# A change to a kernel

A Trainium2 kernel in raw Bass. Each change is traced through the code before it is run; then its result is given, and at the end why.

## The inputs

From the reference program:

~~~python
D_MODEL = 1024
BATCH = 1
SEQ = 1024
DEPTH = 1
DEC_BATCH = 8
DEC_SEQ = 4
PAST_LEN = 256
PAGE_SIZE = 128
W_MIX = D_MODEL
W_A = W_MIX // 4
H_A = 4
DH_A = W_A // H_A
SB_QBLOCK = 128
SB_BIAS_INIT = -6.0
W_B = W_MIX // 4
G_B = 4
DG_B = W_B // G_B
GMLP_CHUNK = 128
W_C = W_MIX // 4
G_C = 4
DG_C = W_C // G_C
POOL_WINDOWS = (2, 4, 8, 16)
POOL_BUF = max(POOL_WINDOWS) - 1
W_D = W_MIX - W_A - W_B - W_C
H_D = 4
DK_D = W_D // H_D
DV_D = W_D // H_D
CONV_K = 4
DELTA_CHUNK = 64
N_MEM = 256
XA_HEADS = 4
XA_DH = D_MODEL // XA_HEADS
N_EXPERTS = 16
N_GROUPS = 4
EXPERTS_PER_GROUP = N_EXPERTS // N_GROUPS
TOP_K = 2
D_EXPERT = 256
ALPHA = (2 * DEPTH) ** 0.25
INIT_BETA = (8 * DEPTH) ** -0.25
LN_EPS = 1e-5
IN_SPLITS = (W_A, W_A, W_A, W_B, W_B, W_C, 3 * W_D, W_D, H_D, H_D)
N_IN = sum(IN_SPLITS)
kernel_name = 'hybrid_sb_gmlp_pool_gdn_moe_step'
~~~

The reference program's inputs, by name, type and shape:

~~~text
x_prompt: float32 [1, 1024, 1024]
x_sample: float32 [8, 4, 1024]
cache_sb_k: float32 [1, 20, 128, 4, 64]
cache_sb_v: float32 [1, 20, 128, 4, 64]
state_pool: float32 [1, 8, 15, 256]
state_conv: float32 [1, 8, 3, 768]
state_delta: float32 [1, 8, 4, 64, 64]
cache_mem_k: float32 [1, 8, 256, 4, 256]
cache_mem_v: float32 [1, 8, 256, 4, 256]
page_table: int32 [8, 2]
mem_prompt: float32 [1, 256, 1024]
ln0_g: float32 [1024]
ln0_b: float32 [1024]
w_in: float32 [1, 1024, 2568]
sb_bias: float32 [1, 4]
gmlp_ln_g: float32 [1, 4, 64]
gmlp_ln_b: float32 [1, 4, 64]
gmlp_ws: float32 [1, 4, 128, 128]
gmlp_bs: float32 [1, 4, 128]
pool_w: float32 [1, 4, 64, 64]
pool_gamma: float32 [1, 256]
conv_w: float32 [1, 4, 768]
dn_a_log: float32 [1, 4]
dn_dt_bias: float32 [1, 4]
dn_norm_g: float32 [1, 64]
w_out: float32 [1, 1024, 1024]
ln1_g: float32 [1, 1024]
ln1_b: float32 [1, 1024]
xa_wq: float32 [1, 1024, 1024]
xa_wk: float32 [1, 1024, 1024]
xa_wv: float32 [1, 1024, 1024]
xa_wo: float32 [1, 1024, 1024]
ln2_g: float32 [1, 1024]
ln2_b: float32 [1, 1024]
w_router: float32 [1024, 16]
router_bias: float32 [16]
ex_wg: float32 [1, 16, 1024, 256]
ex_wu: float32 [1, 16, 1024, 256]
ex_wd: float32 [1, 16, 256, 1024]
ln3_g: float32 [1, 1024]
ln3_b: float32 [1, 1024]
~~~

## The kernel

This version passes the check below. Parts that the changes do not touch are left out, as marked.

~~~python
from contextlib import ExitStack
import numpy as np
import concourse.bass as bass
from concourse import mybir
F32 = mybir.dt.float32
I32 = mybir.dt.int32
R32 = mybir.dt.float32r
ALU = mybir.AluOpType
ACT = mybir.ActivationFunctionType
AX = mybir.AxisListType.X
P = 128
D = 1024
KC = D // P
SEQ = 1024
NT = SEQ // P
# ... lines 16 to 25 left out
CH = 64
# ... lines 27 to 39 left out
def const_blocks():
# ... lines 41 to 43 left out
    chunk = p // CH == f // CH
# ... lines 45 to 149 left out
    c.arena = ctx.enter_context(nc.sbuf_tensor("arena", [P, AR], F32))
# ... lines 151 to 538 left out
def stage_gate_and_pool(c):
    nc, T, O, K = c.nc, c.T, c.O, c.K
    c.place(start=c.scratch, wsT=HEADS * P, wsS=HEADS * NS, bsb=2 * P, bsbS=2 * NS, dT=2 * 256, mix=256, ws4=128)
# ... lines 542 to 547 left out
    dT = c.A("dT").rearrange("p (s n) -> p s n", s=2)
# ... lines 549 to 557 left out
    with nc.Block() as block:
# ... lines 559 to 566 left out
        def _(pe):
# ... lines 568 to 615 left out
            def pools(i):
# ... lines 617 to 620 left out
                for n in range(2):
                    last = nc.tensor.matmul(ps[7][:, n * P:n * P + r], pw[:, n, :], dT[:, i % 2, n * P:n * P + r],
# ... lines 623 to 659 left out
        def _(act):
            act.wait_ge(loaded, 16 * 10)
            for i in range(TILES):
# ... lines 663 to 666 left out
                nc.scalar.copy(dT[:, i % 2, :].rearrange("p (c s) -> p c s", c=2)[:, :, 0:r],
# ... lines 668 to 673 left out
def stage_stick_prompt(c):
# ... lines 675 to 694 left out
    with nc.Block() as block:
# ... lines 696 to 736 left out
        def _(pe):
# ... lines 738 to 760 left out
            def values(n):
# ... lines 762 to 768 left out
                for pair in range(2):
                    last = nc.tensor.matmul(ps[4 + qb % 2][:, pair * 256:(pair + 1) * 256],
                                            vtok[:, kb, pair * P:(pair + 1) * P],
                                            att[:, n % 2, 2 * pair:2 * pair + 2, :].rearrange("p h q -> p (h q)"),
                                            start=(kb == qb and pair == 0), stop=(kb == 0), skip_group_check=True)
# ... lines 774 to 853 left out
def stage_stick_sample(c):
# ... lines 855 to 872 left out
    with nc.Block() as block:
# ... lines 874 to 877 left out
        def _(pe):
# ... lines 879 to 893 left out
            for g in range(NPAGES):
                b, page = g // NPG, g % NPG
                pe.wait_ge(kT_ok, g // 2 + 1)
                for pair in range(2):
                    hh = slice(2 * pair, 2 * pair + 2)
                    last = nc.tensor.matmul(pages[:, page, hh, b, :], kTs[:, g, pair * P:(pair + 1) * P], qv[:, hh, b, :],
# ... lines 900 to 917 left out
            for pair in range(2):
                hh = slice(2 * pair, 2 * pair + 2)
                out = ps[0][:, pair * 64:(pair + 1) * 64]
                nc.tensor.matmul(out, vtok[0:NS, NT, pair * P:(pair + 1) * P], an[0:NS, hh, :].rearrange("p h q -> p (h q)"),
                                 start=(pair == 0), stop=False, skip_group_check=True)
                ov = out.rearrange("p (h b q) -> p h b q", h=2, b=DB)
                for g in range(NPAGES):
                    last = nc.tensor.matmul(ov[:, :, g // NPG, :], Vp[:, g, pair * P:(pair + 1) * P],
                                            att[:, g % NPG, hh, g // NPG, :], start=False, stop=(g == NPAGES - 1),
                                            skip_group_check=True)
# ... lines 928 to 1103 left out
def stage_delta(c):
    nc, T, O, K = c.nc, c.T, c.O, c.K
    kept = dict(u=256, wT=256, eg=256)
    c.place(start=0, dnorm=1, SQ=2 * TOK, S=2 * P, dS=2 * P, **{f"{k}{u}": n for u in range(2) for k, n in kept.items()})
    lane_sizes = dict(kvt=512, gcum=512, DL=512, DT=512, kz=512, qz=512, L=512, Lb=1024, X=512, Y=512, Pm=512,
                      vb=256, kbe=256, kg=512, qg=256, vz=512)
# ... lines 1110 to 1112 left out
    B = {k: [c.A(f"{k}{u}") for u in range(2)] for k in {**lane_sizes, **kept}}
# ... lines 1114 to 1116 left out
    S = c.A("S").rearrange("p (c n) -> p c n", c=2)
# ... lines 1118 to 1132 left out
    for grp in groups:
# ... lines 1134 to 1139 left out
    sx = {k: s("d_" + k) for k in ("zero", "kvt", "kvc", "gcum", "G", "dif", "ddve", "eg", "dexp", "dmask", "kz", "kk", "L",
                                   "intra", "X1", "Xt", "Y1", "Lb", "P", "Pc", "YX", "Y", "scaled", "uw", "uc", "qg",
                                   "vW", "vn", "o", "oc", "S", "dve", "act", "init", "sload", "swS", "swc", "swt",
                                   "svn", "svx", "so", "soc", "sdS", "sSn", "ost", "rs", "rss", "rrn", "rout", "zq", "hin")}
    dims = lambda i: (rows(i), (K("cum64"), K("low64")) if i < NT else (K("cum4", NS, NS), K("low4", NS, NS)))
    def bk(i, n):
        return ps[4 * (i % 2 if i < NT else 0) + n]
# ... lines 1147 to 1156 left out
    with nc.Block() as block:
        @block.gpsimd
        def _(pool):
            for nm in ("kz", "qz", "kg", "vz"):
                for u in range(2):
                    nc.gpsimd.memset(B[nm][u], 0.0).then_inc(sx["zero"], 1)
            nc.gpsimd.memset(c.A("S"), 0.0).then_inc(sx["zero"], 1)
# ... lines 1164 to 1186 left out
        def _(pe):
            pe.wait_ge(sx["zero"], 9)
            for gi, grp in enumerate(groups):
                for i in grp:
                    r = rows(i)
                    if gi >= 1:
                        pe.wait_ge(sx["uc"], 2 * (grp[0] - 1))
                        pe.wait_ge(sx["S"], 2 * grp[0])
                        pe.wait_ge(sx["oc"], 2 * grp[0])
                    for n in range(4):
                        last = nc.tensor.transpose(bk(i, 3)[0:r, n * P:(n + 1) * P], qkvT[:, 2 + n, tok(i)], K("ident"))
                    last.then_inc(sx["kvt"], 1)
                for i in grp:
                    r = rows(i)
                    pe.wait_ge(sx["gcum"], i + 1)
                    nc.tensor.matmul(bk(i, 0)[:, 0:4 * r], K("ones", r, P), B["gcum"][lane(i)][0:r, 0:4 * r],
                                     start=True, stop=True).then_inc(sx["G"], 1)
                for i in grp:
                    r = rows(i)
                    pe.wait_ge(sx["kz"], 4 * i + 4)
                    for n, nm in ((1, "kz"), (2, "qz")):
                        z = v4(B[nm][lane(i)], i)
                        for pair in range(2):
                            last = nc.tensor.matmul(bk(i, n)[0:r, pair * 2 * r:(pair + 1) * 2 * r], qkvT[:, 2 + pair, tok(i)],
                                                    z[:, 2 * pair:2 * pair + 2, :].rearrange("p h t -> p (h t)"),
                                                    start=True, stop=True)
                    last.then_inc(sx["kk"], 1)
                for i in grp:
                    r = rows(i)
                    pe.wait_ge(sx["X1"], i + 1)
                    pe.wait_ge(sx["eg"], 2 * i + 2)
                    X = v4(B["X"][lane(i)], i)
                    for hd in range(HEADS):
                        last = nc.tensor.transpose(bk(i, 0)[0:r, hd * r:(hd + 1) * r], X[0:r, hd, :], K("ident", r, r))
                    last.then_inc(sx["Xt"], 1)
                for l in range(len(LV[grp[0]])):
                    for i in grp:
                        r = rows(i)
                        pe.wait_ge(sx["Lb"], number[(i, l)])
                        if l == 0:
                            pe.wait_ge(sx["Y1"], i + 1)
                        else:
                            pe.wait_ge(sx["Y"], 2 * number[(i, l - 1)])
                        Lb = v4(B["Lb"][lane(i)].rearrange("p (s n) -> p s n", s=2)[:, l % 2, :], i)
                        Y = v4(B["Y"][lane(i)], i)
                        for hd in range(HEADS):
                            last = nc.tensor.matmul(bk(i, 0)[0:r, hd * r:(hd + 1) * r], Lb[0:r, hd, :], Y[0:r, hd, :],
                                                    start=True, stop=True)
                        last.then_inc(sx["P"], 1)
                    for i in grp:
                        r = rows(i)
                        pe.wait_ge(sx["Pc"], number[(i, l)])
                        X, Pm = v4(B["X"][lane(i)], i), v4(B["Pm"][lane(i)], i)
                        for hd in range(HEADS):
                            nc.tensor.matmul(bk(i, 1)[0:r, hd * r:(hd + 1) * r], X[0:r, hd, :], Pm[0:r, hd, :],
                                             start=True, stop=True)
                        for hd in range(HEADS):
                            last = nc.tensor.matmul(bk(i, 2)[0:r, hd * r:(hd + 1) * r], Pm[0:r, hd, :], X[0:r, hd, :],
                                                    start=True, stop=True)
                        last.then_inc(sx["YX"], 1)
                for i in grp:
                    r = rows(i)
                    pe.wait_ge(sx["scaled"], 4 * i + 4)
                    pe.wait_ge(sx["Y"], 2 * number[(i, len(LV[i]) - 1)])
                    Y = v4(B["Y"][lane(i)], i)
                    for hd in range(HEADS):
                        nc.tensor.matmul(bk(i, 3)[0:r, hd * DH:(hd + 1) * DH], Y[0:r, hd, :],
                                         B["vb"][lane(i)][0:r, hd * DH:(hd + 1) * DH], start=True, stop=True)
                    for hd in range(HEADS):
                        q = (hd % 2) * DH
                        last = nc.tensor.matmul(bk(i, 0)[q:q + DH, (hd // 2) * r:(hd // 2 + 1) * r],
                                                B["kbe"][lane(i)][0:r, hd * DH:(hd + 1) * DH], Y[0:r, hd, :],
                                                start=True, stop=True)
                    last.then_inc(sx["uw"], 1)
                if grp[0] < NT:
                    for i in grp:
                        u = lane(i)
                        pe.wait_ge(sx["uc"], 2 * i + 2)
                        pe.wait_ge(sx["qg"], i + 1)
                        wT, qg = v2(B["wT"][u], i), v2(B["qg"][u], i)
                        vz = V("vz", u)
                        dT = V("DT", u)
                        kg = B["kg"][u].rearrange("p (s n) -> p s n", s=2)
                        for cc in range(2):
                            e = 2 * i + cc
                            if e >= 1:
                                pe.wait_ge(sx["S"], e)
                            for pair in range(2):
                                last = nc.tensor.matmul(bk(i, 0)[:, pair * P:(pair + 1) * P], wT[:, pair, :], S[:, pair, :],
                                                        start=True, stop=True)
                            last.then_inc(sx["vW"], 1)
# ... lines 1278 to 1291 stand in the diff
                                    last = nc.tensor.matmul(bk(i, 2)[:, pair * P + hh * DH:pair * P + (hh + 1) * DH],
# ... lines 1293 to 1298 stand in the diff
                    pe.wait_ge(sx["qg"], i + 1)
                    pe.wait_ge(sx["sload"], 16 * DB * HEADS)
                    wT, qg = v2(B["wT"][0], i), v2(B["qg"][0], i)
                    for pair in range(2):
                        for b in range(DB):
                            t = slice(b * DS, (b + 1) * DS)
                            last = nc.tensor.matmul(ps[4][:, pair * NS + b * DS:pair * NS + (b + 1) * DS], SS[:, b, pair, :],
                                                    wT[:, pair, t], start=True, stop=True)
                    last.then_inc(sx["swS"], 1)
                    pe.wait_ge(sx["swc"], 1)
                    for pair in range(2):
                        last = nc.tensor.transpose(ps[5][0:NS, pair * P:(pair + 1) * P], wSs[:, pair, :], K("ident"))
                    last.then_inc(sx["swt"], 1)
                    pe.wait_ge(sx["svn"], 1)
                    vz, dT = V("vz", 0), v4(B["DT"][0], i)
                    for pair in range(2):
                        for hh in range(2):
                            hd = 2 * pair + hh
                            nc.tensor.matmul(ps[6][:, pair * NS:(pair + 1) * NS], vz[0:NS, hd, :], dT[0:NS, hd, :],
                                             start=(pair == 0 and hh == 0), stop=False, skip_group_check=True)
                        for b in range(DB):
                            t = slice(b * DS, (b + 1) * DS)
                            last = nc.tensor.matmul(ps[6][:, pair * NS + b * DS:pair * NS + (b + 1) * DS], SS[:, b, pair, :],
                                                    qg[:, pair, t], start=False, stop=(b == DB - 1), skip_group_check=True)
                    last.then_inc(sx["so"], 1)
                    for hd in range(HEADS):
                        bank = (7, 1, 2, 5)[hd]
                        pe.wait_ge(sx["svx"], hd + 1)
                        nc.tensor.matmul(ps[bank][:, :], B["kg"][0][0:NS, (hd // 2) * P:(hd // 2 + 1) * P],
                                         Vx[0:NS, hd].rearrange("p b n -> p (b n)"), start=True, stop=True).then_inc(sx["sdS"], 1)
            for n in range(2):
                pe.wait_ge(sx["rs"], n + 1)
                for g in range(GRP):
                    bank = ps[(0, 3, 4)[g]]
                    if n:
                        pe.wait_ge(sx["rrn"], g + 1)
                    nc.tensor.matmul(bank[:, 0:GT], K("blk64"), c.rsq[:, n, g * GT:(g + 1) * GT], start=True,
                                     stop=True).then_inc(sx["rss"], 1)
        @block.scalar
        def _(act):
            link = Chain(act, sx["act"])
            nc.scalar.preload_act_table_set(EXPLN)
            for gi, grp in enumerate(groups):
                for i in grp:
                    r = rows(i)
                    act.wait_ge(sx["kvt"], i + 1)
                    nc.scalar.copy(B["kvt"][lane(i)][0:r, :], bk(i, 3)[0:r, :]).then_inc(sx["kvc"], 1)
                for i in grp:
                    r, _ = dims(i)
                    act.wait_ge(sx["ddve"], 2 * i + 2)
                    G = v4(bk(i, 0), i)
                    eg = v2(B["eg"][lane(i)], i)
                    for half in range(2):
                        q = slice(half * DH, (half + 1) * DH)
                        nc.scalar.activation(eg[q], G[q, half:4:2, :], ACT.Exp).then_inc(sx["eg"], 1)
                    for nm, sc in (("DL", -1.0), ("DT", 1.0)):
                        a = v4(B[nm][lane(i)], i)[0:r]
                        nc.scalar.activation(a, a, ACT.Exp, scale=sc).then_inc(sx["dexp"], 1)
                for i in grp:
                    r = rows(i)
                    act.wait_ge(sx["Xt"], i + 1)
                    nc.scalar.copy(B["Y"][lane(i)][0:r, 0:4 * r], bk(i, 0)[0:r, 0:4 * r]).then_inc(sx["Y1"], 1)
                for l in range(len(LV[grp[0]])):
                    for i in grp:
                        r = rows(i)
                        act.wait_ge(sx["P"], number[(i, l)])
                        nc.scalar.copy(B["Pm"][lane(i)][0:r, 0:4 * r], bk(i, 0)[0:r, 0:4 * r]).then_inc(sx["Pc"], 1)
                for i in grp:
                    r = rows(i)
                    act.wait_ge(sx["uw"], i + 1)
                    nc.scalar.copy(B["u"][lane(i)][0:r, :], bk(i, 3)[0:r, 0:256]).then_inc(sx["uc"], 1)
                    nc.scalar.copy(B["wT"][lane(i)][:, 0:2 * r], bk(i, 0)[:, 0:2 * r]).then_inc(sx["uc"], 1)
                if grp[0] < NT:
                    for i in grp:
                        for cc in range(2):
                            act.wait_ge(sx["o"], 2 * i + cc + 1)
                            nc.scalar.copy(odT[:, :, i * P + cc * CH:i * P + (cc + 1) * CH],
                                           bk(i, 1)[:, 0:P].rearrange("p (c t) -> p c t", c=2)).then_inc(sx["oc"], 1)
                else:
                    act.wait_ge(sx["swS"], 1)
                    nc.scalar.copy(wSs, ps[4][:, 0:2 * NS].rearrange("p (c t) -> p c t", c=2)).then_inc(sx["swc"], 1)
                    act.wait_ge(sx["so"], 1)
                    nc.scalar.copy(odT[:, :, SEQ:TOK], ps[6][:, 0:2 * NS].rearrange("p (c t) -> p c t", c=2)).then_inc(sx["oc"], 1)
            act.wait_ge(sx["oc"], 2 * NT + 1)
            for n in range(2):
                nc.scalar.activation(c.rsq[:, n, :], odT[:, n, :], ACT.Square).then_inc(sx["rs"], 1)
            for n in range(2):
                for g in range(GRP):
                    act.wait_ge(sx["rss"], GRP * n + g + 1)
                    t = c.rrn[:, n, g * GT:(g + 1) * GT]
                    link(nc.scalar.activation(t, ps[(0, 3, 4)[g]][:, 0:GT], ACT.Ln, bias=c.eps6, scale=1.0 / DH))
                    nc.scalar.activation(t, t, ACT.Exp, scale=-0.5).then_inc(sx["rrn"], 1)
        @block.vector
        def _(dve):
            link = Chain(dve, sx["dve"])
            dve.wait_ge(sx["zero"], 9)
            for gi, grp in enumerate(groups):
                for i in grp:
# ... lines 1397 to 1403 stand in the diff
                    if i == NT:
                        for nm in ("kz", "qz"):
                            nc.vector.memset(B[nm][0], 0.0).then_inc(sx["zq"], 1)
                        dve.wait_ge(sx["zq"], 2)
                    for nm, ch in (("kz", 2), ("qz", 0)):
                        z = v4(B[nm][u], i)
                        for half in range(2):
                            q = slice(half * DH, (half + 1) * DH)
                            nc.vector.tensor_copy(z[q, half:4:2, :], qkvT[q, ch:ch + 2, tok(i)]).then_inc(sx["kz"], 1)
                for i in grp:
                    r = rows(i)
                    u = lane(i)
                    dve.wait_ge(sx["G"], i + 1)
                    gcb = c.log_decay[0:r, i, :].unsqueeze(2).to_broadcast([r, HEADS, r])
                    d = v4(B["gcum"][u], i)[0:r]
                    nc.vector.tensor_tensor(d, v4(bk(i, 0), i)[0:r], gcb, ALU.subtract).then_inc(sx["dif"], 1)
                    dve.wait_ge(sx["dif"], i + 1)
                    nc.vector.tensor_scalar(v4(B["DL"][u], i)[0:r], d, 0.0, None, ALU.max).then_inc(sx["ddve"], 1)
                    nc.vector.tensor_scalar(v4(B["DT"][u], i)[0:r], d, 0.0, None, ALU.min).then_inc(sx["ddve"], 1)
                for i in grp:
                    r = rows(i)
                    u = lane(i)
                    dve.wait_ge(sx["kvc"], i + 1)
                    kv = B["kvt"][u].rearrange("p (q h d) -> p q h d", q=2, h=HEADS)
                    def by(col):
                        return col[0:r, i, :].unsqueeze(2).to_broadcast([r, HEADS, DH])
                    hd_view = lambda ap: ap.rearrange("p (h d) -> p h d", h=HEADS)
                    nc.vector.tensor_tensor(hd_view(B["vb"][u])[0:r], kv[0:r, 1], by(c.beta), ALU.mult).then_inc(sx["scaled"], 1)
                    nc.vector.tensor_tensor(hd_view(B["kbe"][u])[0:r], kv[0:r, 0], by(c.be), ALU.mult).then_inc(sx["scaled"], 1)
                    kg = B["kg"][u].rearrange("p (s h d) -> p s h d", s=2, h=HEADS)
                    if i < NT:
                        for cc in range(2):
                            q = slice(cc * CH, (cc + 1) * CH)
                            nc.vector.tensor_tensor(kg[q, cc], kv[q, 0], c.kgf[q, i, :].unsqueeze(2).to_broadcast([CH, HEADS, DH]),
                                                    ALU.mult).then_inc(sx["scaled"], 1)
                    else:
                        nc.vector.tensor_tensor(kg[0:r, 0], kv[0:r, 0], by(c.kgf), ALU.mult).then_inc(sx["scaled"], 2)
                    dve.wait_ge(sx["eg"], 2 * i + 2)
                    nc.vector.tensor_tensor(v2(B["qg"][u], i), qkvT[:, 0:2, tok(i)], v2(B["eg"][u], i), ALU.mult).then_inc(sx["qg"], 1)
                for i in grp:
                    r = rows(i)
                    u = lane(i)
                    dve.wait_ge(sx["kk"], i + 1)
                    dve.wait_ge(sx["dmask"], 2 * i + 2)
                    L, DL, X = (v4(B[nm][u], i)[0:r] for nm in ("L", "DL", "X"))
                    for hd in range(HEADS):
                        ins = nc.vector.scalar_tensor_tensor(L[:, hd, :], v4(bk(i, 1), i)[0:r, hd, :], c.beta[0:r, i, hd:hd + 1],
                                                             DL[:, hd, :], ALU.mult, ALU.mult)
                        link(ins) if hd < HEADS - 1 else ins.then_inc(sx["L"], 1)
                    dt = v4(B["DT"][u], i)[0:r]
                    nc.vector.tensor_tensor(dt, v4(bk(i, 2), i)[0:r], dt, ALU.mult).then_inc(sx["intra"], 1)
                    dve.wait_ge(sx["L"], i + 1)
                    link(nc.vector.tensor_tensor(X, L, K("lvl1", r, r).unsqueeze(1).to_broadcast([r, HEADS, r]), ALU.mult))
                    nc.vector.scalar_tensor_tensor(X, X, -1.0, K("ident", r, r).unsqueeze(1).to_broadcast([r, HEADS, r]),
                                                   ALU.mult, ALU.add).then_inc(sx["X1"], 1)
                for l in range(len(LV[grp[0]])):
                    for i in grp:
                        r = rows(i)
                        u = lane(i)
                        dve.wait_ge(sx["YX"], number[(i, l)])
                        Y, X = B["Y"][u][0:r, 0:4 * r], B["X"][u][0:r, 0:4 * r]
                        if l == 0:
                            dve.wait_ge(sx["Y1"], i + 1)
                            dve.wait_ge(sx["X1"], i + 1)
                        nc.vector.tensor_tensor(Y, Y, bk(i, 1)[0:r, 0:4 * r], ALU.subtract).then_inc(sx["Y"], 1)
                        nc.vector.tensor_tensor(X, X, bk(i, 2)[0:r, 0:4 * r], ALU.subtract).then_inc(sx["Y"], 1)
                        if l + 1 < len(LV[i]):
                            dve.wait_ge(sx["Y"], 2 * number[(i, l)])
                if grp[0] < NT:
                    for i in grp:
                        u = lane(i)
                        r = P
                        eg = v2(B["eg"][u], i)
                        dve.wait_ge(sx["uc"], 2 * i + 2)
                        for cc in range(2):
                            e = 2 * i + cc
                            q = slice(cc * CH, (cc + 1) * CH)
                            dve.wait_ge(sx["vW"], 2 * e + 1)
                            for pair in range(2):
                                for hh in range(2):
                                    hd = 2 * pair + hh
                                    nc.vector.tensor_tensor(V("vz", u)[q, hd, hh * DH:(hh + 1) * DH],
                                                            B["u"][u][q, hd * DH:(hd + 1) * DH],
                                                            bk(i, 0)[q, hd * DH:(hd + 1) * DH], ALU.subtract)\
                                        .then_inc(sx["vn"] if hd == 3 else sx["init"], 1)
                            dve.wait_ge(sx["vW"], 2 * e + 2)
                            link(nc.vector.tensor_tensor(dS, bk(i, 2)[:, 0:256].rearrange("p (c n) -> p c n", c=2),
                                                         K("blk64").unsqueeze(1).to_broadcast([P, 2, P]), ALU.mult))
                            for pair in range(2):
                                ins = nc.vector.scalar_tensor_tensor(S[:, pair, :], S[:, pair, :],
                                                                     eg[:, pair, cc * CH + CH - 1:cc * CH + CH], dS[:, pair, :],
                                                                     ALU.mult, ALU.add)
# ... lines 1496 to 1501 stand in the diff
                    dve.wait_ge(sx["swt"], 1)
                    dve.wait_ge(sx["uc"], 2 * i + 2)
                    for hd in range(HEADS):
                        hh = hd % 2
                        ins = nc.vector.tensor_tensor(V("vz", 0)[0:NS, hd, hh * DH:(hh + 1) * DH],
                                                      B["u"][0][0:NS, hd * DH:(hd + 1) * DH],
                                                      ps[5][0:NS, hd * DH:(hd + 1) * DH], ALU.subtract)
                        link(ins) if hd < 3 else ins.then_inc(sx["svn"], 1)
                    dve.wait_ge(sx["svn"], 1)
                    sel = K("blk4", NS, NS)[:, 0:NS:DS]
                    for hd in range(HEADS):
                        hh = hd % 2
                        vn = V("vz", 0)[0:NS, hd, hh * DH:(hh + 1) * DH].unsqueeze(1).to_broadcast([NS, DB, DH])
                        nc.vector.tensor_tensor(Vx[0:NS, hd], vn, sel.unsqueeze(2).to_broadcast([NS, DB, DH]),
                                                ALU.mult).then_inc(sx["svx"], 1)
                    eg = v2(B["eg"][0], i)
                    for hd in range(HEADS):
                        pair, hh = hd // 2, hd % 2
                        q = slice(hh * DH, (hh + 1) * DH)
                        gl = eg[q, pair, DS - 1:NS:DS].unsqueeze(2).to_broadcast([DH, DB, DH])
                        link(nc.vector.tensor_tensor(Sn[q, hd], SS[q, :, pair, q], gl, ALU.mult))
                        dve.wait_ge(sx["sdS"], hd + 1)
                        bank = (7, 1, 2, 5)[hd]
                        nc.vector.tensor_tensor(Sn[q, hd], ps[bank][q, :].rearrange("p (b n) -> p b n", b=DB), Sn[q, hd],
                                                ALU.add).then_inc(sx["ost"], 1)
            for n in range(2):
                for g in range(GRP):
                    t = slice(g * GT, (g + 1) * GT)
                    dve.wait_ge(sx["rrn"], GRP * n + g + 1)
                    link(nc.vector.scalar_tensor_tensor(odT[:, n, t], odT[:, n, t], c.A("dnorm")[:, 0:1], c.rrn[:, n, t],
                                                        ALU.mult, ALU.mult))
                    nc.vector.tensor_tensor(oT[:, 6 + n, t], odT[:, n, t], zT[:, n, t], ALU.mult).then_inc(sx["rout"], 1)
        @block.sync
        def _(sp):
            sp.dma_start(c.h[:, 0:NT, :], c.tokens_dram[0:SEQ, :].rearrange("(i p) d -> p i d", p=P)).then_inc(sx["hin"], 16)
            sp.dma_start(c.h[0:NS, NT, :], c.tokens_dram[SEQ:TOK, :]).then_inc(sx["hin"], 16)
            sp.wait_ge(sx["sSn"], 1)
            for hd in range(HEADS):
                q = slice((hd % 2) * DH, (hd % 2 + 1) * DH)
                for b in range(DB):
                    sp.dma_start(SS[q, b, hd // 2, q], T['state_delta'][0, b, hd]).then_inc(sx["sload"], 16)
            for hd in range(HEADS):
                q = slice((hd % 2) * DH, (hd % 2 + 1) * DH)
                sp.dma_start(O['delta_prompt'][0, 0, hd], S[q, hd // 2, q]).then_inc(sx["soc"], 16)
            for hd in range(HEADS):
                q = slice((hd % 2) * DH, (hd % 2 + 1) * DH)
                sp.wait_ge(sx["ost"], hd + 1)
                sp.dma_start(O['delta_sample'][0, :, hd].rearrange("b k v -> k b v"), Sn[q, hd]).then_inc(sx["soc"], 16)
            sp.wait_ge(sx["soc"], 16 * 2 * HEADS)
            sp.wait_ge(sx["hin"], 32)
def three_passes(nc, out, high, low, w_high, w_low, start, stop):
    nc.tensor.matmul(out, high, w_high, start=start, stop=False)
    nc.tensor.matmul(out, high, w_low, start=False, stop=False)
    return nc.tensor.matmul(out, low, w_high, start=False, stop=stop)
def stage_residual(c, tag, src, weight, gain, shift, split):
    nc, T, O, K = c.nc, c.T, c.O, c.K
    c.place(start=c.res_at, rw=KC * D, rwh=KC * D, rg=D, rb=D)
    c.place(start=c.split_at, sh=2 * D, sl=2 * D)
    wview = lambda x: x.rearrange("p (k n) -> p k n", k=KC)
    w, wh, wl = wview(c.A("rw")), wview(c.rounded(f"{tag}_w_high", "rwh")), wview(c.rounded(f"{tag}_w_low", "rw"))
    sview = lambda x: x.rearrange("p (s k t) -> p s k t", s=2, k=KC)
    sh, sl = sview(c.rounded(f"{tag}_s_high", "sh")), sview(c.rounded(f"{tag}_s_low", "sl"))
    g, b = c.A("rg"), c.A("rb")
    h, hT, ps = c.h, c.hT, c.ps
    s = lambda n: c.sem(f"{tag}_{n}")
    w_in = [s(f"w{n}") for n in range(4)]
    ln_in, prod, added, stats, rstd_ok, normed, turned, hT_ok, low_ok = (
        s("ln"), s("prod"), s("added"), s("stats"), s("rstd"), s("normed"), s("turned"), s("hT"), s("low"))
    wh_ok, wl_ok, sh_ok, sl_ok = s("wh"), s("wl"), s("sh"), s("sl")
    dve_chain, act_chain = s("dve"), s("act")
    wv = T[weight][0].rearrange("(k p) n -> p k n", p=P)
    def piece(x, n):
        q, kh = n // 2, n % 2
        return x[:, 4 * kh:4 * kh + 4, q * 512:(q + 1) * 512]
    def tile(i):
        return slice(i * P, i * P + rows(i))
    def bank4(q, r):
        return ps[4 + q][:, 0:4 * r].rearrange("p (k t) -> p k t", k=4)
    with nc.Block() as block:
        @block.sync
# ... lines 1582 to 2063 left out
            nc.tensor.matmul(ps[1][:, 0:TE], K("before"), c.A("mask"), start=True, stop=False)
# ... lines 2065 to 2361 left out
def stage_combine(c):
    nc, T, O = c.nc, c.T, c.O
    S = 6
    c.place(start=0, z=S * D, cg=D, cb=D)
    z = c.A("z").rearrange("p (s d) -> p s d", s=S)
# ... lines 2367 to 2369 left out
    z_in = [s(f"z{n}") for n in range(S)]
    ln_in, summed, stats, scaled, gained, normed, stored, dve_chain, act_chain = (
        s("ln"), s("summed"), s("stats"), s("scaled"), s("gained"), s("normed"), s("stored"), s("dve"), s("act"))
    with nc.Block() as block:
# ... lines 2374 to 2383 left out
        def _(gp):
            def gather(n):
                i, q = n // 2, n % 2
                if n >= S:
                    gp.wait_ge(summed, n - S + 1)
                r = rows(i)
                gp.indirect_dma_start(z[0:r, n % S, :], None, c.rows_dram.rearrange("s p d -> (s p) d"),
                                      bass.IndirectOffsetOnAxis(ap=c.slot[0:r, q * TILES + i:q * TILES + i + 1], axis=0))\
                    .then_inc(z_in[n % S], 16)
            for n in range(S):
                gather(n)
            gp.wait_ge(ln_in, 32)
            for i in range(TILES):
                for n in (S + 2 * i, S + 2 * i + 1):
# ... lines 2398 to 2403 left out
        def _(dve):
            link = Chain(dve, dve_chain)
            def sum_up(i):
                r = rows(i)
                for q in range(2):
                    n = 2 * i + q
                    dve.wait_ge(z_in[n % S], 16 * (n // S + 1))
                    if q == 1:
                        dve.wait_ge(summed, n)
                    nc.vector.scalar_tensor_tensor(h[0:r, i, :], z[0:r, n % S, :], c.gate[0:r, q * TILES + i:q * TILES + i + 1],
# ... lines 2414 to 2489 left out
~~~

## The check

Each version is built for the chip and then run in the instruction-level simulator with its race detector on. The run must end, and the outputs must be finite and agree with the reference within bounds. A version can fail by a data race, a semaphore race, a deadlock, NaN or inf, wrong values, a read of memory that it has not written, or a refusal by the build. The simulator fills memory that was never written with NaN and refuses most reads of bytes that still belong to an earlier tile.

## Change 1, to the kernel above

~~~diff
--- before.py
+++ after.py
@@ -1278,14 +1278,11 @@
                             t = slice(cc * CH, (cc + 1) * CH)
                             if e >= 1:
                                 pe.wait_ge(sx["oc"], e)
+                            out = lambda pair: bk(i, 1)[:, pair * CH:(pair + 1) * CH]
+                            for pair in range(2):
+                                nc.tensor.matmul(out(pair), S[:, pair, :], qg[:, pair, t], start=(pair == 0), stop=False,
+                                                 skip_group_check=True)
                             pe.wait_ge(sx["vn"], e + 1)
-                            for pair in range(2):
-                                out = bk(i, 1)[:, pair * CH:(pair + 1) * CH]
-                                nc.tensor.matmul(out, S[:, pair, :], qg[:, pair, t], start=True, stop=False)
-                                for hh in range(2):
-                                    hd = 2 * pair + hh
-                                    last = nc.tensor.matmul(out, vz[:, hd, :], dT[:, hd, t], start=False, stop=(hh == 1))
-                            last.then_inc(sx["o"], 1)
                             for pair in range(2):
                                 vp = B["vz"][u][:, pair * 256:(pair + 1) * 256].rearrange("p (h n) -> p h n", h=2)
                                 for hh in range(2):
@@ -1293,6 +1290,12 @@
                                                             kg[:, cc, pair * P:(pair + 1) * P], vp[:, hh, hh * DH:(hh + 1) * DH],
                                                             start=True, stop=True)
                             last.then_inc(sx["vW"], 1)
+                            for pair in range(2):
+                                for hh in range(2):
+                                    hd = 2 * pair + hh
+                                    last = nc.tensor.matmul(out(pair), vz[:, hd, :], dT[:, hd, t], start=False, stop=(hh == 1),
+                                                            skip_group_check=True)
+                            last.then_inc(sx["o"], 1)
                 else:
                     i = NT
                     pe.wait_ge(sx["uc"], 2 * i + 2)
@@ -1397,7 +1400,7 @@
                     r, (cum, low) = dims(i)
                     u = lane(i)
                     if gi >= 1:
-                        dve.wait_ge(sx["vW"], 4 * grp[0])
+                        dve.wait_ge(sx["o"], 2 * grp[0])
                     gb = c.g[0:r, i, :].unsqueeze(2).to_broadcast([r, HEADS, r])
                     nc.vector.tensor_tensor(v4(B["gcum"][u], i)[0:r], cum.unsqueeze(1).to_broadcast([r, HEADS, r]), gb,
                                             ALU.mult).then_inc(sx["gcum"], 1)
@@ -1496,6 +1499,7 @@
                                 link(ins) if pair == 0 else ins.then_inc(sx["S"], 1)
                             dve.wait_ge(sx["S"], e + 1)
                     if grp[0] == NT - 2:
+                        dve.wait_ge(sx["o"], 2 * NT)
                         nc.vector.memset(c.A("SS"), 0.0).then_inc(sx["sSn"], 1)
                 else:
                     i = NT
~~~

### Trace

1. Hunks.
 - PE, prompt loop: the two `S`×`qg` matmuls into `bk(i, 1)` move above `pe.wait_ge(sx["vn"], e + 1)`, with `start=(pair == 0)`. `out` becomes a lambda.
 - PE: the four `vz`×`dT` matmuls and the `o` increment move below the `bk(i, 2)` matmuls and their `vW` increment.
 - DVE, group head: the wait becomes `o >= 2 * grp[0]` instead of `vW >= 4 * grp[0]`.
 - DVE, after the last prompt pair: `o >= 2 * NT` before the `SS` memset.

2. Accumulation bits in `bk(i, 1)`. Pair 0 starts and pair 1 does not. Is pair 1 added to old bytes? The Trainium skill's PSUM page says a first matmul clears the bits of the whole 2 KiB bank on the quadrants it writes. `S[:, pair, :]` has 128 columns, so all four quadrants clear. Pair 1, columns 64..127, finds clear bits and overwrites. The four later matmuls use `start=False` and find set bits on columns 0..127, so they add. Between them only `bk(i, 2)` takes `start=True`, a different bank. A second start on pair 1 would be harmful here, and it is gone. `ps[6]` in the sample branch is built the same way.

3. What did the early matmuls lose by passing the `vn` wait? They read `qg` and `S` and write `bk(i, 1)`. `qg` is covered by `pe.wait_ge(sx["qg"], i + 1)`. `S` at e=0 is covered by `zero >= 9`, and at e=5 by `S >= 5`, at e=15 by `S >= 15`. The bank's last reader within the group is DVE's `Y - bk(i, 1)`. PE passed `Y >= 2 * number[(i, last)]` before `uw`, so that read is over. ACT's copy of earlier events is covered by `oc >= e`, which stays ahead of the new matmuls.

4. Can DVE overwrite `S` while the early matmuls read it? DVE updates `S` after `vW >= 2e + 2`. That increment rides on a matmul issued after the `S`×`qg` ones, and the TensorE page gives matmuls program-order start and end. For e=0: reads, then vW=2, then the update. Ordered.

5. The late matmuls read `vz` and `dT` after vW=2e+2 is posted. Who rewrites `vz`? At e=0, DVE next writes rows 64..127 for e=1 only after `vW >= 3`. The matmul carrying 3 follows the o matmuls of e=0 on PE, so they have finished. From i=0 to i=1 the lane differs. From i=1 to i=2 (lane 0), the write waits for vW=9, again later than o=4.

6. `dT`, `kg`, `qg` in the next group. After e=3, DVE may run ahead once vW=8 while PE still runs the o matmuls of e=3. The head wait is now `o >= 4` for grp[0]=2, and o counts one per event: 2 tiles × 2 = 4. For grp[0]=8 it is 16, the total of the prompt events. Every DVE write to `DT`, `qg`, `kg` follows that wait; ACT's Exp on `DT` follows `ddve`. Completion of o also implies all the earlier vW, so the replaced wait loses nothing.

7. `SS` memset: it sits before the next group head, so the head wait cannot serve it. The placement line is left out, so overlap with lane buffers is not visible. The added wait for 16 covers every prompt PE read either way. `Vx`, `Sn` and `wSs` are written after later PE results.

8. Deadlock. o of event e needs `vn` e+1; vn needs the first vW of e and `uc`. DVE's `S` needs the second vW, which does not wait for o. PE at e+1 waits `oc >= e+1`, fed by ACT after o of e, already issued. At the end o=16 arrives with no wait on DVE's memset. No cycle.

9. Bank neighbours. While PE writes `bk(i, 1)`, DVE reads `bk(i, 0)` and later `bk(i, 2)`: other banks. `bk(i, 2)` for e+1 is written after `S >= e + 1`, when its old read is done. ACT's read of `bk(i, 1)` starts at o=e+1 and PE's return waits for `oc`.

10. Names. The lambda captures `i`, constant until the late calls; `t`, `vz`, `dT`, `qg` are bound earlier. `o` has a single incrementer, PE in order, so a second waiter creates no ambiguity.

11. Pool's lines are left out; nothing printed there depends on the moved increment. The riskiest access is the late `dT` and `vz` read against the next group's DVE writes, closed by `dve.wait_ge(sx["o"], 2 * grp[0])`. No fault was found, so a pass is expected.

Verdict before the run: it passes the check (chance of passing: 92 in 100).

### Result

The version passed the check.

## Why change 1 passed

A near version failed with a data race:

~~~text
RaceCondition: Single-core race (core 0)
WRITE(arena) without proper synchronization with prior op READ(arena) which is PE instruction #1914, but this WRITE is only synchronized with PE instructions through #1913.
Prior Instruction I-5271 :  PE Matmult out=[dt.float32@bank5_set:[[512, 128], [1, 64]]] in=[dt.float32@arena_set+22400:[[31600, 128], [1, 64]], dt.float32@arena_set+28224:[[31600, 128], [1, 128]]] start_tensor_calc=False stop_tensor_calc=False tile_size=(128, 128) tile_position=(0, 0) 
Current Instruction I-6263 : DVE Memset wait:S[d_S]>=16 out=[dt.float32@arena_set+20800:[[31600, 128], [1, 2048]]] mode=Const constant=0  update:S[d_sSn]++1
~~~

From that version to this one:

~~~diff
--- before.py
+++ after.py
@@ -1401,5 +1401,5 @@
                     u = lane(i)
                     if gi >= 1:
-                        dve.wait_ge(sx["vW"], 4 * grp[0])
+                        dve.wait_ge(sx["o"], 2 * grp[0])
                     gb = c.g[0:r, i, :].unsqueeze(2).to_broadcast([r, HEADS, r])
                     nc.vector.tensor_tensor(v4(B["gcum"][u], i)[0:r], cum.unsqueeze(1).to_broadcast([r, HEADS, r]), gb,
@@ -1500,4 +1500,5 @@
                             dve.wait_ge(sx["S"], e + 1)
                     if grp[0] == NT - 2:
+                        dve.wait_ge(sx["o"], 2 * NT)
                         nc.vector.memset(c.A("SS"), 0.0).then_inc(sx["sSn"], 1)
                 else:
~~~

The weakest place is the `SS` memset after the last prompt pair. The change issues the `vz`×`dT` matmuls after the `bk(i, 2)` matmuls that carry `vW`. DVE's chain to the memset runs through `vW` and then `S`, so it says nothing about those later reads.

The near version shows this. Its DVE Memset waited only `S[d_S]>=16` and writes 2048 elements from arena+20800, up to 22847. PE instruction #1914 reads 64 elements at arena+22400, inside that range, and writes bank5, which is `bk(i, 1)` of an odd tile. The `S`×`qg` matmuls into that bank have the same 64-wide and 128-wide operands, but they come before the matmul that carries `vW`, which DVE had waited for; the uncovered read is therefore a `vz`×`dT` matmul, and `SS` overlaps the `dT` data. DVE was ordered only through #1913, likely the matmul that carried the last `vW`.

This version adds `dve.wait_ge(sx["o"], 2 * NT)`. With `NT` = 8 the value is 16, one `o` per prompt event, posted on the last of the four matmuls. The Trainium skill's TensorE page has matmuls start and end in program order, so `o` = 16 covers all of them. In the kernel before the change the `vz`×`dT` matmuls preceded `vW`, so the `S` chain already covered them.

On a chip. No chip run of this version is shown, and a pass in the simulator leaves that open.

The trace in hindsight. Step 7 decided it: "The added wait for 16 covers every prompt PE read either way." It had to leave the overlap open because the placement line is left out; the near version's message settles that `SS` shares bytes with the `dT` operand.

Step 11 is false in its ranking: "The riskiest access is" the late read "against the next group's DVE writes, closed by `dve.wait_ge(sx["o"], 2 * grp[0])`". The write that raced is the `SS` memset in the last prompt group, and `dve.wait_ge(sx["o"], 2 * NT)` closes it.

Step 5 took the two lanes as alternating, though the definition of `lane` is left out. The values of steps 5 and 6 recount: `vW` 3 and 9, `o` 4 and 16.

To carry over. When matmuls are moved behind the increment that other engines' waits rely on, check each later write to their operand bytes, including a memset of a differently named buffer placed over the same arena range, for a wait that covers the moved matmuls, such as one on their own semaphore or on a later matmul's increment.
